# A change to a kernel

A Trainium2 kernel in Tile. Each change is traced through the code before it is run; then its result is given, and at the end why.

## The inputs

From the reference program:

~~~python
D_MODEL = 2048
BATCH = 1
SEQ = 256
DEPTH = 1
CHUNK = 64
Q_BLOCK = 128
ATT_HEADS = 4
ATT_HEAD_DIM = 128
ATT_V_DIM = 2 * ATT_HEAD_DIM
ATT_WIDTH = ATT_HEADS * ATT_V_DIM
ROPE_THETA = 10000.0
CONV_CH = D_MODEL - ATT_WIDTH
CONV_WIDTH = 31
QK_COLS = ATT_HEADS * 2 * ATT_HEAD_DIM
IN_COLS = 2 * QK_COLS + ATT_WIDTH + 2 * CONV_CH
MIX_WIDTH = ATT_WIDTH + CONV_CH
FFN_HIDDEN = int(math.ceil(8 * D_MODEL / 3 / 256) * 256)
EPS = 1e-6
LN_EPS = 1e-5
kernel_name = "hybrid_diffattn_conformerconv_block"
_drawn_inputs = setup_inputs
def setup_inputs(seed: int = 0) -> dict:
    key = jax.random.key(seed)
    ks = jax.random.split(key, 20)
    f32 = jnp.float32
    L = DEPTH
    d = ATT_HEAD_DIM
    nrm = lambda k, shape, s: jax.random.normal(k, shape, f32) * s
    return {
        "x": jax.random.normal(ks[0], (BATCH, SEQ, D_MODEL), f32),
        "norm1_g": 1.0 + nrm(ks[1], (L, D_MODEL), 0.02),
        "w_in": nrm(ks[2], (L, D_MODEL, IN_COLS), D_MODEL ** -0.5),
        "q_norm_g": 1.0 + nrm(ks[3], (L, d), 0.02),
        "k_norm_g": 1.0 + nrm(ks[4], (L, d), 0.02),
        "lambda_q1": nrm(ks[5], (L, d), 0.1),
        "lambda_k1": nrm(ks[6], (L, d), 0.1),
        "lambda_q2": nrm(ks[7], (L, d), 0.1),
        "lambda_k2": nrm(ks[8], (L, d), 0.1),
        "subln_g": 1.0 + nrm(ks[9], (L, ATT_V_DIM), 0.02),
        "conv_w": nrm(ks[10], (L, CONV_WIDTH, 1, CONV_CH), CONV_WIDTH ** -0.5),
        "conv_b": nrm(ks[11], (L, CONV_CH), 0.02),
        "conv_ln_g": 1.0 + nrm(ks[12], (L, CONV_CH), 0.02),
        "conv_ln_b": nrm(ks[13], (L, CONV_CH), 0.02),
        "w_out": nrm(ks[14], (L, MIX_WIDTH, D_MODEL), MIX_WIDTH ** -0.5),
        "norm2_g": 1.0 + nrm(ks[15], (L, D_MODEL), 0.02),
        "w_gate": nrm(ks[16], (L, D_MODEL, FFN_HIDDEN), D_MODEL ** -0.5),
        "w_up": nrm(ks[17], (L, D_MODEL, FFN_HIDDEN), D_MODEL ** -0.5),
        "w_down": nrm(ks[18], (L, FFN_HIDDEN, D_MODEL), FFN_HIDDEN ** -0.5),
    }
def setup_inputs(seed=0):
    import zlib
    import numpy as np
    out = dict(_drawn_inputs(seed))
    spreads = {}
    factors = {'norm1_g': 2.857,
     'q_norm_g': 5.88,
     'k_norm_g': 5.66,
     'lambda_k2': 3.823,
     'subln_g': 5.333,
     'conv_b': 3.369,
     'conv_ln_g': 6.362,
     'conv_ln_b': 7.004,
     'norm2_g': 4.373}
    for name, (base, spread) in spreads.items():
        noise = np.random.default_rng([zlib.crc32(name.encode()), seed]).standard_normal(out[name].shape)
        drawn = base * np.exp(spread * noise) if base else spread * noise
        out[name] = __import__('jax').numpy.asarray(drawn.astype(out[name].dtype))
    for name, factor in factors.items():
        out[name] = (out[name] * factor).astype(out[name].dtype)
    return out
~~~

## The kernel

This version passes the check below.

~~~python
import math
from collections import deque
from contextlib import ExitStack
import numpy as np
import concourse.bass as bass
import concourse.tile as tile
from concourse import mybir
from concourse.masks import make_identity
from concourse._compat import with_exitstack
F32 = mybir.dt.float32
F32R = mybir.dt.float32r
AF = mybir.ActivationFunctionType
ALU = mybir.AluOpType
AX = mybir.AxisListType
P = 128
D = 2048
S = 256
NM = S // P
CHUNK = 64
H = 4
DH = 128
E = 2 * DH
CC = 1024
NCT = CC // P
W = 31
FF = 5632
KD = D // P
N = 512
EPS = 1e-6
LN_EPS = 1e-5
LAMBDA_INIT = 0.8 - 0.6 * math.exp(0.0)
THETA = 10000.0
MASKED = -3.0e38
ROWS = (("norm1_g", "g1", KD), ("norm2_g", "g2", KD), ("subln_g", "sg", 2),
        ("conv_b", "cb", NCT), ("conv_ln_g", "lg", NCT), ("conv_ln_b", "lb", NCT))
VECS = ("q_norm_g", "k_norm_g", "lambda_q1", "lambda_k1", "lambda_q2", "lambda_k2")
NR = sum(n for _, _, n in ROWS)
AT = {key: sum(n for _, _, n in ROWS[:i]) for i, (_, key, _) in enumerate(ROWS)}
NK = 2
WARM = (14, 5)
XPARTS = (range(0, 2), range(2, 4), range(4, 8), range(8, 12), range(12, 16))
CONV_BLOCKS = (1, 1, 2, 2, 2)
DEBUG = 1
AHEAD = 3
RAW_BUFS = 5
AUX = 4
HL_BUFS = 4
KTILE_US = 1.29
TAP_US = 0.396
CHAIN_US = 0.127
LO_US = 0.568
FGROUPS = (6, 5)
def rope_constants():
    inv = np.float32(THETA) ** (-np.arange(0, DH, 2, dtype=np.float32) / np.float32(DH))
    ang = np.arange(S, dtype=np.float32)[:, None] * inv[None, :].astype(np.float32)
    c, s = np.cos(ang), np.sin(ang)
    return np.ascontiguousarray(
        np.stack([np.concatenate([c, c], -1), np.concatenate([-s, s], -1)], 1).astype(np.float32)
    )
@with_exitstack
def tile_block(
    ctx: ExitStack,
    tc: tile.TileContext,
    x, w_in, conv_w, w_out, w_gate, w_up, w_down, gains, vecs, rope, out,
):
    nc = tc.nc
    PSUM = bass.MemoryType.PSUM
    act, dve, pool, pe, sp = nc.scalar, nc.vector, nc.gpsimd, nc.tensor, nc.sync
    const = ctx.enter_context(tc.tile_pool(name="const", bufs=1))
    lhs = ctx.enter_context(tc.tile_pool(name="lhs", bufs=KD))
    wp = ctx.enter_context(tc.tile_pool(name="wp", bufs=4))
    small = ctx.enter_context(tc.tile_pool(name="small", bufs=4))
    prestack = ExitStack()
    pre = prestack.enter_context(tc.tile_pool(name="pre", bufs=2))
    acc_ps = ctx.enter_context(tc.tile_pool(name="acc", bufs=4, space=PSUM))
    aux_ps = ctx.enter_context(tc.tile_pool(name="aux", bufs=AUX, space=PSUM))
    h = [const.tile([P, D], F32, tag=f"h{m}", name=f"h{m}") for m in range(NM)]
    ident = const.tile([P, P], F32, tag="ident", name="ident")
    make_identity(nc, ident)
    neghalf = const.tile([P, 8], F32, tag="neghalf", name="neghalf")
    pool.memset(neghalf, -0.5)
    def warm_up(n):
        warm = aux_ps.tile([P, N], F32, tag="aux", name="ps_warm")
        for _ in range(n):
            pe.transpose(warm[:, :P], ident, ident)
    warm_up(WARM[0])
    rows = const.tile([NR, P], F32, tag="rows", name="rows")
    act.dma_start(out=rows, in_=gains)
    act.copy(small.tile([P, 8], F32, tag="rsq", name="first"), neghalf)
    cols = const.tile([P, NR], F32, tag="cols", name="cols")
    def gain_columns():
        ps = aux_ps.tile([P, N], F32, tag="aux", name="ps_cols")
        pe.transpose(ps[:, :NR], rows, ident[:NR, :NR])
        act.copy(cols, ps[:, :NR])
    def col(key, k):
        return cols[:, AT[key] + k : AT[key] + k + 1]
    cw = const.tile([P, NCT, W], F32, tag="cw", name="cw")
    gcs = {}
    neg_lam = const.tile([P, 1], F32, tag="neg_lam", name="neg_lam")
    cw_rows = [pre.tile([W, N], F32, tag="va", name="cw_rows") for _ in range(CC // N)]
    rt = pre.tile([P, NM, 2, DH], F32, tag="vb", name="rt")
    gb = pre.tile([P, 2, DH], F32, tag="p1", name="gb")
    lamv = pre.tile([P, 4, DH], F32, tag="vc", name="lamv")
    def late_loads():
      for i in range(CC // N):
        sp.dma_start(out=cw_rows[i], in_=conv_w.rearrange("o w i c -> (o w i) c")[:, i * N : (i + 1) * N])
      for t, v in ((gb, vecs[:2]), (lamv, vecs[2:])):
        sp.dma_start(out=t, in_=v.rearrange("(o v) d -> o v d", o=1).to_broadcast(list(t.shape)))
      sp.dma_start(out=rt, in_=rope.rearrange("(m p) c d -> p m c d", p=P))
    def late_constants():
        late_loads()
        yield from lag(4)
        pw = aux_ps.tile([P, N], F32, tag="aux", name="ps_cw")
        for ct in range(NCT):
            pe.transpose(pw[:, ct * W : (ct + 1) * W], cw_rows[ct * P // N][:, ct * P % N : ct * P % N + P], ident[:W, :W])
        act.copy(cw.rearrange("p c w -> p (c w)"), pw[:, : NCT * W])
        while not normed:
            yield
        yield from lag(16)
        pool.tensor_scalar(cols[:, AT["sg"] : AT["sg"] + 2], cols[:, AT["sg"] : AT["sg"] + 2],
                           1.0 - LAMBDA_INIT, 0.0, ALU.mult, ALU.add)
        pool.tensor_scalar(gb[:, 0, :], gb[:, 0, :], 1.0 / math.sqrt(DH), 0.0, ALU.mult, ALU.add)
        hd = DH // 2
        for i, key in enumerate("qk"):
            for m in range(NM):
                t = const.tile([P, 2, DH], F32, tag=f"gcs{key}{m}", name=f"gcs{key}{m}")
                pool.tensor_tensor(t[:, 0, :], rt[:, m, 0, :], gb[:, i, :], ALU.mult)
                pool.tensor_tensor(t[:, 1, :hd], rt[:, m, 1, :hd], gb[:, i, hd:], ALU.mult)
                pool.tensor_tensor(t[:, 1, hd:], rt[:, m, 1, hd:], gb[:, i, :hd], ALU.mult)
                gcs[key, m] = t
        lp = pre.tile([P, 2, DH], F32, tag="att", name="lp")
        for i in range(2):
            pool.tensor_tensor(lp[:, i, :], lamv[:, 2 * i, :], lamv[:, 2 * i + 1, :], ALU.mult)
        yield from lag(4)
        dve.tensor_reduce(ls, lp, AX.X, ALU.add)
    ls = const.tile([P, 2], F32, tag="ls", name="ls")
    def negative_lambda():
        le = const.tile([P, 2], F32, tag="le", name="le")
        act.activation(le, ls, AF.Exp)
        pool.tensor_tensor(neg_lam, le[:, 1:2], le[:, 0:1], ALU.subtract)
        pool.tensor_scalar(neg_lam, neg_lam, 1.0, -LAMBDA_INIT, ALU.mult, ALU.add)
    def rsqrt_mean(dst, ss, n, eps):
        k = dst.shape[-1]
        t = small.tile([P, 8], F32, tag="rsq", name="rsq")
        pool.tensor_scalar(t[:, :k], ss, 1.0 / n, eps, ALU.mult, ALU.add)
        pool.tensor_tensor(dst, t[:, :k], neghalf[:, :k], ALU.pow)
    def lhs_pair(pfx, k):
        hi = lhs.tile([P, S], F32R, tag="lhi", name=f"{pfx}hi{k}")
        lo = lhs.tile([P, S], F32R, tag="llo", name=f"{pfx}lo{k}")
        return hi, lo
    def split_scaled(pair, src, scale):
        hi, lo = pair
        act.activation(hi, src, AF.Copy, scale=scale)
        dve.scalar_tensor_tensor(lo, src, scale, hi.bitcast(F32), ALU.mult, ALU.subtract)
    running = []
    def start(gen):
        running.append(gen)
    def resume():
        for g in list(running):
            if next(g, StopIteration) is StopIteration:
                running.remove(g)
    def lag(n):
        for _ in range(n):
            yield
    held = [0]
    def room(n, hold=0):
        while held[0] + n > AUX:
            yield
        held[0] += hold
    side = []
    credit = [0.0]
    turn = [0]
    def spend(us):
        credit[0] -= us
    def run_side():
        credit[0] = min(credit[0] + KTILE_US, KTILE_US)
        while side and credit[0] > 0:
            side_step()
    def side_step():
        two = side[:2]
        turn[0] += 1
        q = two[turn[0] % len(two)]
        spend(TAP_US if len(two) > 1 else TAP_US + CHAIN_US)
        q.popleft()()
        if not q:
            side.remove(q)
    chunks = []
    before = {}
    def block(w, cols, ks, xs, done=None, bkey=None, first=True, last=True, spare=False, cuts=()):
        ks = list(ks)
        cols = [(cols, N)] if isinstance(cols, int) else cols
        width = sum(n for _, n in cols)
        bkey = bkey if bkey is not None else ("b", len(chunks))
        i = 0
        cuts = list(cuts)
        while i < len(ks):
            part = ks[i : i + (cuts.pop(0) if cuts else NK * N // width)]
            i += len(part)
            chunks.append(dict(w=w, k0=part[0], nk=len(part), cols=cols, width=width, xs=xs, bkey=bkey,
                               first=part[0] == ks[0] and first, last=last and i == len(ks),
                               done=done if i == len(ks) else None, spare=spare))
    def split_chunk(w, k0, nk, cols, width, **_):
        view = lambda t: t.rearrange("p (k n) -> p k n", n=width)[:, :nk]
        raw = view(wp.tile([P, NK * N], F32, tag="raw", name="raw", bufs=RAW_BUFS))
        o = 0
        for c, n in cols:
            sp.dma_start(out=raw[:, :, o : o + n],
                         in_=w[k0 * P : (k0 + nk) * P, c : c + n].rearrange("(k p) n -> p k n", p=P))
            o += n
        hi = view(wp.tile([P, NK * N], F32R, tag="whi", name="whi", bufs=HL_BUFS))
        lo = view(wp.tile([P, NK * N], F32R, tag="wlo", name="wlo", bufs=HL_BUFS))
        act.copy(hi, raw)
        dve.tensor_tensor(lo, raw, hi.bitcast(F32), ALU.subtract)
        spend(LO_US * nk * width / N)
        return hi, lo
    def operand(xs, k):
        while (pair := xs(k)) is None:
            if DEBUG: print("late", k, len(side))
            while side:
                side_step()
            resume()
        return pair
    now=[0]
    def ev(*a):
        print('EV',now[0],*a,'held',held[0],'side',sum(len(q) for q in side))
    accs = {}
    def multiply(c, hi, lo):
        key = c["bkey"]
        if c["first"]:
            if c["spare"]:
                while held[0] + NM > AUX:
                    resume()
                held[0] += NM
                accs[key] = [aux_ps.tile([P, N], F32, tag="aux", name="acc") for _ in range(NM)]
            else:
                accs[key] = [acc_ps.tile([P, N], F32, tag="acc", name="acc") for _ in range(NM)]
        width = c["width"]
        ps = [t[:, :width] for t in accs[key]]
        nk = c["nk"]
        for j in range(nk):
            xhi, xlo = operand(c["xs"], c["k0"] + j)
            for m in range(NM):
                ms = slice(m * P, (m + 1) * P)
                pe.matmul(ps[m], xhi[:, ms], hi[:, j, :], start=c["first"] and j == 0, stop=False)
                pe.matmul(ps[m], xlo[:, ms], hi[:, j, :], start=False, stop=False)
        resume()
        run_side()
        for m in range(NM):
            ms = slice(m * P, (m + 1) * P)
            for j in range(nk):
                xhi, _ = operand(c["xs"], c["k0"] + j)
                pe.matmul(ps[m], xhi[:, ms], lo[:, j, :], start=False, stop=c["last"] and j == nk - 1)
        resume()
        run_side()
        if c["done"]:
            start(c["done"](ps))
    def run_chunks():
        ready = deque()
        n = len(chunks)
        i = 0
        for t in range(n):
            while i < min(n, t + 1 + lead(t)):
                if i in before:
                    before[i]()
                ready.append(split_chunk(**chunks[i]))
                i += 1
            now[0]=t
            multiply(chunks[t], *ready.popleft())
        while running:
            resume()
    xT = {}
    rstd1 = [const.tile([P, 1], F32, tag=f"rstd1_{m}", name=f"rstd1_{m}") for m in range(NM)]
    ss1 = [small.tile([P, D // N], F32, tag=f"ss1_{m}", name=f"ss1_{m}", bufs=1) for m in range(NM)]
    def square_sum(src, accum, **kw):
        junk = pre.tile([P, N], F32, tag="junk", name="junk", bufs=1)
        act.activation(junk[:, : src.shape[-1]], src, AF.Square, accum_out=accum, **kw)
    def x_load(ks):
        cs = slice(ks[0] * P, (ks[-1] + 1) * P)
        for m in range(NM):
            sp.dma_start(out=h[m][:, cs], in_=x[m * P : (m + 1) * P, cs])
    def x_part(ks):
        for k in ks:
            ps = aux_ps.tile([P, N], F32, tag="aux", name="ps_x")
            for m in range(NM):
                pe.transpose(ps[:, m * P : (m + 1) * P], h[m][:, k * P : (k + 1) * P], ident)
            xT[k] = lhs_pair("x", k)
            split_scaled(xT[k], ps[:, :S], col("g1", k))
    def x_rest():
        c = 0
        for part in XPARTS[1:]:
            x_part(part)
            yield
            yield
            if part[-1] % (N // P) == N // P - 1:
                for m in range(NM):
                    square_sum(h[m][:, c * N : (c + 1) * N], ss1[m][:, c : c + 1])
                c += 1
        for m in range(NM):
            ss = small.tile([P, 1], F32, tag="ss1", name="ss1")
            dve.tensor_reduce(ss, ss1[m], AX.X, ALU.add)
            rsqrt_mean(rstd1[m], ss, D, EPS)
        yield
        normed.append(True)
    normed = []
    NB = N // P
    HN = N // 2
    upad = [pre.tile([P, NB, S + W - 1], F32, tag=f"upad{b}", name=f"upad{b}", bufs=1) for b in range(CC // N)]
    for b in range(CC // N):
        pool.memset(upad[b][:, :, : W - 1], 0.0)
    y = pre.tile([P, NCT, S], F32, tag="y", name="y", bufs=1)
    def glu_done(c0, nc_, ps):
        ev('glu_done',c0)
        w = nc_ * P
        while not normed:
            yield
        yield
        sig = []
        for m in range(NM):
            sig.append(pre.tile([P, HN], F32, tag="p1", name="sig"))
            act.activation(sig[m][:, :w], ps[m][:, :w], AF.Sigmoid, scale=rstd1[m])
        yield from lag(2)
        us = []
        for m in range(NM):
            u = pre.tile([P, HN], F32, tag="wt", name="u", bufs=4)
            dve.scalar_tensor_tensor(u[:, :w], ps[m][:, w:], rstd1[m], sig[m][:, :w], ALU.mult, ALU.mult)
            us.append(u)
        spend(0.25)
        yield from lag(3)
        yield from room(1)
        pt = aux_ps.tile([P, 2, S], F32, tag="aux", name="ps_u")
        for j in range(nc_):
            for m in range(NM):
                pe.transpose(pt[:, j, m * P : (m + 1) * P], us[m][:, j * P : (j + 1) * P], ident)
        act.copy(upad[c0 // NB][:, c0 % NB : c0 % NB + nc_, W - 1 :], pt[:, :nc_])
        yield
        cts = range(c0, c0 + nc_)
        for ct in cts:
            act.activation(y[:, ct, :], upad[ct // NB][:, ct % NB, :S], AF.Identity,
                           bias=col("cb", ct), scale=cw[:, ct, :1])
            side.append(deque((lambda k=k, ct=ct: tap(k, ct)) for k in range(1, W)))
    def tap(k, ct):
        src = upad[ct // NB][:, ct % NB, k : k + S]
        wk = cw[:, ct, k : k + 1]
        dve.scalar_tensor_tensor(y[:, ct, :], src, wk, y[:, ct, :], ALU.mult, ALU.add)
        if k == W - 1:
            tapped[ct // NB] += 1
            if tapped[ct // NB] == NB:
                start(conv_back(ct // NB))
    tapped = [0, 0]
    ytok = {}
    stats = [small.tile([P, 2, dve.BN_STATS_DIM], F32, tag=f"stats{m}", name=f"stats{m}", bufs=1) for m in range(NM)]
    mixc = {}
    mixa = {}
    def conv_back(b):
        ev('conv_back',b)
        pts = []
        yield from room(2, 2)
        for m in range(NM):
            pt = aux_ps.tile([P, N], F32, tag="aux", name="ps_y")
            for i in range(NB):
                pe.transpose(pt[:, i * P : (i + 1) * P], y[:, b * NB + i, m * P : (m + 1) * P], ident)
            pts.append(pt)
        yield
        for m in range(NM):
            dve.bn_stats(stats[m][:, b, :], pts[m])
            yt = upad[b].rearrange("p c s -> p (c s)")[:, m * N : (m + 1) * N]
            act.copy(yt, pts[m])
            ytok[m, b] = yt
        held[0] -= 2
        spend(0.3)
        if b == 0:
            return
        yield
        lnr, lnb = [], []
        for m in range(NM):
            mv = small.tile([P, 2], F32, tag="mv", name="mv")
            dve.bn_aggr(mv, stats[m].rearrange("p a b -> p (a b)"))
            r = small.tile([P, 1], F32, tag="lnr", name="lnr")
            rsqrt_mean(r, mv[:, 1:2], 1.0, LN_EPS)
            nmr = small.tile([P, 1], F32, tag="lnb", name="lnb")
            pool.tensor_tensor(nmr, mv[:, 0:1], r, ALU.mult)
            pool.tensor_scalar(nmr, nmr, -1.0, 0.0, ALU.mult, ALU.add)
            lnr.append(r)
            lnb.append(nmr)
        yield
        yield
        for b in range(2):
            for m in range(NM):
                act.activation(ytok[m, b], ytok[m, b], AF.Identity, bias=lnb[m], scale=lnr[m])
            yield
        for b in range(2):
            for t in range(NB // 2):
                yield from room(1)
                pt = aux_ps.tile([P, 2, S], F32, tag="aux", name="ps_ln")
                for j in range(2):
                    i = 2 * t + j
                    for m in range(NM):
                        pe.transpose(pt[:, j, m * P : (m + 1) * P], ytok[m, b][:, i * P : (i + 1) * P], ident)
                for j in range(2):
                    ct = b * NB + 2 * t + j
                    z = pre.tile([P, S], F32, tag="z", name="z")
                    act.activation(z, pt[:, j, :], AF.Silu, bias=col("lb", ct), scale=col("lg", ct))
                    hi = pre.tile([P, S], F32R, tag="mchi", name=f"mchi{ct}", bufs=NCT)
                    lo = pre.tile([P, S], F32R, tag="mclo", name=f"mclo{ct}", bufs=NCT)
                    act.copy(hi, z)
                    dve.tensor_tensor(lo, z, hi.bitcast(F32), ALU.subtract)
                    mixc[ct] = (hi, lo)
                    ev('mixc',ct)
                spend(0.7)
                yield
    v_sb = [pre.tile([P, H * E], F32, tag=f"v{m}", name=f"v{m}", bufs=1) for m in range(NM)]
    qkT = {key: pre.tile([P, 2 * H, S], F32, tag=f"{key}T", name=f"{key}T", bufs=1) for key in "qk"}
    def qk_done(key, b, ps):
        ev('qk_done',key,b)
        for m in range(NM):
            yield
            start(qk_rows(key, b, m, ps[m]))
            yield
        if key == "q":
            while not all((k, b, m) in placed for k in "qk" for m in range(NM)):
                yield
            if b == 0:
                negative_lambda()
            for hd in (2 * b, 2 * b + 1):
                start(attend_scores(hd))
                yield from lag(4)
    placed = set()
    def qk_rows(key, b, m, ps):
        G = N // DH
        ss = small.tile([P, G], F32, tag="ssq", name="ssq")
        for j in range(G):
            square_sum(ps[:, j * DH : (j + 1) * DH], ss[:, j : j + 1], scale=rstd1[m])
        f = small.tile([P, G], F32, tag="fq", name="fq")
        rsqrt_mean(f, ss, DH, EPS)
        pool.tensor_scalar(f, f, rstd1[m], 0.0, ALU.mult, ALU.add)
        yield from lag(2)
        qn = pre.tile([P, G, DH], F32, tag="va", name="qn")
        for j in range(G):
            act.activation(qn[:, j, :], ps[:, j * DH : (j + 1) * DH], AF.Copy, scale=f[:, j : j + 1])
        yield from lag(2)
        t1 = pre.tile([P, G, DH], F32, tag="vb", name="t1")
        t2 = pre.tile([P, G, DH], F32, tag="vc", name="t2")
        tab = gcs[key, m]
        hd = DH // 2
        bc = lambda ap, n: ap.unsqueeze(1).to_broadcast([P, G, n])
        dve.tensor_tensor(t1, qn, bc(tab[:, 0, :], DH), ALU.mult)
        dve.tensor_tensor(t2[:, :, :hd], qn[:, :, hd:], bc(tab[:, 1, :hd], hd), ALU.mult)
        dve.tensor_tensor(t2[:, :, hd:], qn[:, :, :hd], bc(tab[:, 1, hd:], hd), ALU.mult)
        dve.tensor_tensor(t1, t1, t2, ALU.add)
        spend(1.65)
        yield from lag(4)
        yield from room(1)
        pt = aux_ps.tile([P, G, P], F32, tag="aux", name="ps_qk")
        for j in range(G):
            pe.transpose(pt[:, j, :], t1[:, j, :], ident)
        act.copy(qkT[key][:, b * G : (b + 1) * G, m * P : (m + 1) * P], pt)
        placed.add((key, b, m))
    wTs = {}
    def attend_scores(hd):
        scs = []
        yield
        yield from room(2, 2)
        for m in range(NM):
            L = (m + 1) * P
            sc = aux_ps.tile([P, 2, S], F32, tag="aux", name="ps_s")
            for c in range(2):
                g = 2 * hd + c
                pe.matmul(sc[:, c, :L], qkT["q"][:, g, m * P : (m + 1) * P], qkT["k"][:, g, :L],
                          start=True, stop=True)
            scs.append(sc)
        yield from lag(2)
        nmxs, prs, sms = [], [], []
        for m in range(NM):
            L = (m + 1) * P
            sc = scs[m]
            dve.memset(sc[:CHUNK, :, L - CHUNK : L], MASKED)
            nmx = small.tile([P, 2], F32, tag="nmx", name="nmx")
            dve.tensor_reduce(nmx, sc[:, :, :L], AX.X, ALU.max, negate=True)
            nmxs.append(nmx)
        spend(0.1)
        yield from lag(3)
        for m in range(NM):
            L = (m + 1) * P
            pr = pre.tile([P, 2, S], F32, tag="pr", name="pr", bufs=4)
            sm = small.tile([P, 2], F32, tag="sm", name="sm")
            for c in range(2):
                act.activation(pr[:, c, :L], scs[m][:, c, :L], AF.Exp, bias=nmxs[m][:, c : c + 1],
                               accum_out=sm[:, c : c + 1])
            prs.append(pr)
            sms.append(sm)
        held[0] -= 2
        yield from lag(2)
        rs, a1s = [], []
        for m in range(NM):
            r = small.tile([P, 2], F32, tag="r", name="r")
            dve.reciprocal(r, sms[m])
            a1 = small.tile([P, 1], F32, tag="a1", name="a1")
            pool.tensor_tensor(a1, r[:, 1:2], neg_lam, ALU.mult)
            rs.append(r)
            a1s.append(a1)
        spend(0.3)
        yield from lag(2)
        p1s = []
        for m in range(NM):
            L = (m + 1) * P
            p1 = pre.tile([P, S], F32, tag="p1", name="p1")
            act.activation(p1[:, :L], prs[m][:, 1, :L], AF.Copy, scale=a1s[m])
            p1s.append(p1)
        yield from lag(2)
        wts = []
        for m in range(NM):
            L = (m + 1) * P
            wt = pre.tile([P, S], F32, tag="wt", name="wt", bufs=4)
            dve.scalar_tensor_tensor(wt[:, :L], prs[m][:, 0, :L], rs[m][:, 0:1], p1s[m][:, :L], ALU.mult, ALU.add)
            wts.append(wt)
        spend(0.4)
        yield from lag(4)
        yield from room(1)
        pt = aux_ps.tile([P, 3, P], F32, tag="aux", name="ps_wt")
        pe.transpose(pt[:, 0, :], wts[0][:, :P], ident)
        pe.transpose(pt[:, 1, :], wts[1][:, :P], ident)
        pe.transpose(pt[:, 2, :], wts[1][:, P:], ident)
        wT = qkT["q"][:, 2 * hd : 2 * hd + 2, :].rearrange("p g s -> p (g s)")[:, : 3 * P].rearrange("p (k s) -> p k s", k=3)
        act.copy(wT, pt)
        wTs[hd] = wT
        ev('wT',hd)
    def v_done(b, ps):
        ev('v_done',b)
        yield
        for m in range(NM):
            act.activation(v_sb[m][:, b * N : (b + 1) * N], ps[m], AF.Copy, scale=rstd1[m])
        yield
        for hd in (2 * b, 2 * b + 1):
            start(attend_values(hd))
            yield
    def attend_values(hd):
        while hd not in wTs:
            yield
        wT = wTs.pop(hd)
        ev('av start',hd)
        rs, atts = [], []
        yield from room(1, 1)
        o = aux_ps.tile([P, NM, E], F32, tag="aux", name="ps_o")
        for m in range(NM):
            for k in range(m + 1):
                pe.matmul(o[:, m, :], wT[:, (0 if m == 0 else 1 + k), :], v_sb[k][:, hd * E : (hd + 1) * E],
                          start=k == 0, stop=k == m)
        yield
        for m in range(NM):
            ss = small.tile([P, 1], F32, tag="sso", name="sso")
            square_sum(o[:, m, :], ss)
            r = small.tile([P, 1], F32, tag="ro", name="ro")
            rsqrt_mean(r, ss, E, EPS)
            rs.append(r)
        yield
        yield
        for m in range(NM):
            at_ = pre.tile([P, E], F32, tag="att", name="att")
            act.activation(at_, o[:, m, :], AF.Copy, scale=rs[m])
            atts.append(at_)
        held[0] -= 1
        yield
        yield from room(1)
        pt = aux_ps.tile([P, 2, S], F32, tag="aux", name="ps_at")
        for e in range(2):
            for m in range(NM):
                pe.transpose(pt[:, e, m * P : (m + 1) * P], atts[m][:, e * P : (e + 1) * P], ident)
        for e in range(2):
            mixa[2 * hd + e] = lhs_pair("a", 2 * hd + e) if hd >= 2 else tuple(
                pre.tile([P, S], F32R, tag=t, name=t, bufs=4) for t in ("mahi", "malo"))
            split_scaled(mixa[2 * hd + e], pt[:, e, :], col("sg", e))
            ev('mixa',2*hd+e)
        spend(-0.9)
    hT = {}
    ss2 = [const.tile([P, 4], F32, tag=f"ss2_{m}", name=f"ss2_{m}") for m in range(NM)]
    rstd2 = [const.tile([P, 1], F32, tag=f"rstd2_{m}", name=f"rstd2_{m}") for m in range(NM)]
    def out_done(n, ps):
        ev('out_done',n)
        cs = slice(n * N, (n + 1) * N)
        for m in range(NM):
            dve.tensor_tensor(h[m][:, cs], h[m][:, cs], ps[m], ALU.add)
        if n == 2:
            held[0] -= NM
        yield
        for t in range(N // P):
            k = n * (N // P) + t
            yield from room(1)
            pt = aux_ps.tile([P, N], F32, tag="aux", name="ps_h")
            for m in range(NM):
                pe.transpose(pt[:, m * P : (m + 1) * P], h[m][:, k * P : (k + 1) * P], ident)
            hT[k] = lhs_pair("h", k)
            split_scaled(hT[k], pt[:, :S], col("g2", k))
            if t % 2:
                yield
        for m in range(NM):
            square_sum(h[m][:, cs], ss2[m][:, n : n + 1])
        if n == D // N - 1:
            yield
            for m in range(NM):
                ss = small.tile([P, 1], F32, tag="ssh", name="ssh")
                dve.tensor_reduce(ss, ss2[m], AX.X, ALU.add)
                rsqrt_mean(rstd2[m], ss, D, EPS)
            yield
            yield
            prestack.close()
            ffn["pool"] = ctx.enter_context(tc.tile_pool(name="ffn", bufs=1))
    ffn = {}
    actT = {}
    sil = {}
    def silu_done(ps):
        yield
        for m in range(NM):
            sil[m] = ffn["pool"].tile([P, N], F32, tag="sil", name="sil", bufs=4)
            act.activation(sil[m], ps[m], AF.Silu, scale=rstd2[m])
    def up_done(j, ps):
        fp = ffn["pool"]
        yield
        aa = []
        for m in range(NM):
            a = fp.tile([P, N], F32, tag="a", name="a", bufs=4)
            dve.scalar_tensor_tensor(a, ps[m], rstd2[m], sil[m], ALU.mult, ALU.mult)
            aa.append(a)
        yield
        for t in range(N // P // 2):
            pt = aux_ps.tile([P, 2, S], F32, tag="aux", name="ps_a")
            for i in range(2):
                for m in range(NM):
                    c = (2 * t + i) * P
                    pe.transpose(pt[:, i, m * P : (m + 1) * P], aa[m][:, c : c + P], ident)
            hi = fp.tile([P, 2, S], F32R, tag="ahi", name="ahi", bufs=FGROUPS[0] * 2)
            lo = fp.tile([P, 2, S], F32R, tag="alo", name="alo", bufs=FGROUPS[0] * 2)
            act.copy(hi, pt)
            dve.tensor_tensor(lo, pt, hi.bitcast(F32), ALU.subtract)
            for i in range(2):
                actT[j * (N // P) + 2 * t + i] = (hi[:, i, :], lo[:, i, :])
            yield
    def down_done(g, n, ps):
        cs = slice(n * N, (n + 1) * N)
        for m in range(NM):
            dve.tensor_tensor(h[m][:, cs], h[m][:, cs], ps[m], ALU.add)
            if g == len(FGROUPS) - 1:
                sp.dma_start(out=out[m * P : (m + 1) * P, cs], in_=h[m][:, cs])
        yield
    QC, KC, VC, AC, GC = 0, 1024, 2048, 3072, 4096
    fx, fh, fa = xT.get, hT.get, actT.get
    fm = lambda k: mixa.get(k) if k < 8 else mixc.get(k - 8)
    c0 = 0
    for nc_ in CONV_BLOCKS:
        block(w_in, [(GC + c0 * P, nc_ * P), (AC + c0 * P, nc_ * P)], range(KD), fx,
              lambda ps, c0=c0, nc_=nc_: glu_done(c0, nc_, ps), cuts=[len(p) for p in XPARTS] if c0 == 0 else ())
        c0 += nc_
    for b in range(2):
        block(w_in, KC + b * N, range(KD), fx, lambda ps, b=b: qk_done("k", b, ps))
        block(w_in, QC + b * N, range(KD), fx, lambda ps, b=b: qk_done("q", b, ps))
    for b in range(2):
        block(w_in, VC + b * N, range(KD), fx, lambda ps, b=b: v_done(b, ps))
    for ks, first, last in ((range(0, 4), True, False), (range(4, 8), False, False), (range(8, 16), False, True)):
        for n in range(3):
            block(w_out, n * N, ks, fm, (lambda ps, n=n: out_done(n, ps)) if last else None,
                  bkey=("o", n), first=first, last=last, spare=n == 2)
    block(w_out, 3 * N, range(16), fm, lambda ps: out_done(3, ps))
    j0 = 0
    for g, nb in enumerate(FGROUPS):
        for j in range(j0, j0 + nb):
            block(w_gate, j * N, range(KD), fh, silu_done)
            block(w_up, j * N, range(KD), fh, lambda ps, j=j: up_done(j, ps))
        for n in range(D // N):
            block(w_down, n * N, range(j0 * 4, (j0 + nb) * 4), fa, lambda ps, g=g, n=n: down_done(g, n, ps))
        j0 += nb
    lead = lambda t: 1 if t < len(XPARTS) else AHEAD
    for c, part in enumerate(XPARTS):
        before[c] = lambda part=part: x_load(part)
    before[0] = lambda: (x_load(XPARTS[0]), gain_columns(), x_part(XPARTS[0]), warm_up(WARM[1]), start(x_rest()))
    before[len(XPARTS)] = lambda: start(late_constants())
    run_chunks()
_FLAT = {"x": (S, D), "w_in": (D, 5120), "conv_w": (1, W, 1, CC), "w_out": (D, D), "w_gate": (D, FF),
         "w_up": (D, FF), "w_down": (FF, D)}
def kernel(**inputs):
    import concourse.bacc as _bacc
    from concourse.bass_utils import run_bass_kernel_spmd as _run
    nc = _bacc.Bacc("TRN2", target_bir_lowering=False, num_devices=1)
    arrays, args = {}, []
    given = {name: np.asarray(inputs[name]).reshape(shape) for name, shape in _FLAT.items()}
    given["gains"] = np.concatenate([np.asarray(inputs[name]).reshape(n, P) for name, _, n in ROWS])
    given["vecs"] = np.concatenate([np.asarray(inputs[name]).reshape(1, DH) for name in VECS])
    given["rope"] = rope_constants()
    for name, a in given.items():
        a = np.ascontiguousarray(a)
        arrays[f"in_{name}_dram"] = a
        args.append(nc.dram_tensor(f"in_{name}_dram", a.shape, mybir.dt.from_np(a.dtype), kind="ExternalInput").ap())
    args.append(nc.dram_tensor("out_0_dram", (S, D), F32, kind="ExternalOutput").ap())
    with tile.TileContext(nc) as tc, tc.manual_schedule():
        tile_block(tc, *args)
    r = _run(nc, [arrays], core_ids=[0])
    return np.asarray(r.results[0]["out_0_dram"]).reshape(1, S, D)
~~~

## The check

Each version is built for the chip and then run in the instruction-level simulator with its race detector on. The run must end, and the outputs must be finite and agree with the reference within bounds. A version can fail by a data race, a semaphore race, a deadlock, NaN or inf, wrong values, a read of memory that it has not written, or a refusal by the build. The simulator fills memory that was never written with NaN and refuses most reads of bytes that still belong to an earlier tile. Tile gives a tile its slot at its first write; tiles of one tag take their slots in the order in which the code first writes them, while other ready work may be reordered; a deadlock over slots is found when the kernel is built. The race detector takes semaphore waits and drains, with what follows from them, as order. Queue order serves between TensorE's matmuls and transposes, except in the row-tile case below; on another engine it does not order a compute instruction's write after an earlier compute instruction's read, whatever the distance. It also counts as data races, when nothing orders them, two engines on one PSUM bank and 32-partition quadrant, reads included; two matmuls from different row tiles of one tiling mode into one bank and quadrant; and two Pool instructions in which different Q7 cores both read or both write the same 16 partitions, the cores being counted from each operand's start partition. A wait on an engine's compute instruction covers its earlier compute instructions. Most reads of SBUF or PSUM bytes last written under another tensor's name are refused, padding included.

## Change 1, to the kernel above

~~~diff
--- before.py
+++ after.py
@@ -99,7 +99,7 @@
     neg_lam = const.tile([P, 1], F32, tag="neg_lam", name="neg_lam")
     cw_rows = [pre.tile([W, N], F32, tag="va", name="cw_rows") for _ in range(CC // N)]
     rt = pre.tile([P, NM, 2, DH], F32, tag="vb", name="rt")
-    gb = pre.tile([P, 2, DH], F32, tag="p1", name="gb")
+    gb = pre.tile([P, 2, DH], F32, tag="att", name="gb", bufs=4)
     lamv = pre.tile([P, 4, DH], F32, tag="vc", name="lamv")
     def late_loads():
       for i in range(CC // N):
@@ -117,9 +117,8 @@
         while not normed:
             yield
         yield from lag(16)
-        pool.tensor_scalar(cols[:, AT["sg"] : AT["sg"] + 2], cols[:, AT["sg"] : AT["sg"] + 2],
-                           1.0 - LAMBDA_INIT, 0.0, ALU.mult, ALU.add)
-        pool.tensor_scalar(gb[:, 0, :], gb[:, 0, :], 1.0 / math.sqrt(DH), 0.0, ALU.mult, ALU.add)
+        act.mul(cols[:, AT["sg"] : AT["sg"] + 2], cols[:, AT["sg"] : AT["sg"] + 2], 1.0 - LAMBDA_INIT)
+        act.mul(gb[:, 0, :], gb[:, 0, :], 1.0 / math.sqrt(DH))
         hd = DH // 2
         for i, key in enumerate("qk"):
             for m in range(NM):
@@ -128,7 +127,7 @@
                 pool.tensor_tensor(t[:, 1, :hd], rt[:, m, 1, :hd], gb[:, i, hd:], ALU.mult)
                 pool.tensor_tensor(t[:, 1, hd:], rt[:, m, 1, hd:], gb[:, i, :hd], ALU.mult)
                 gcs[key, m] = t
-        lp = pre.tile([P, 2, DH], F32, tag="att", name="lp")
+        lp = pre.tile([P, 2, DH], F32, tag="att", name="lp", bufs=4)
         for i in range(2):
             pool.tensor_tensor(lp[:, i, :], lamv[:, 2 * i, :], lamv[:, 2 * i + 1, :], ALU.mult)
         yield from lag(4)
@@ -398,7 +397,7 @@
                         pe.transpose(pt[:, j, m * P : (m + 1) * P], ytok[m, b][:, i * P : (i + 1) * P], ident)
                 for j in range(2):
                     ct = b * NB + 2 * t + j
-                    z = pre.tile([P, S], F32, tag="z", name="z")
+                    z = pre.tile([P, S], F32, tag="p1", name="z")
                     act.activation(z, pt[:, j, :], AF.Silu, bias=col("lb", ct), scale=col("lg", ct))
                     hi = pre.tile([P, S], F32R, tag="mchi", name=f"mchi{ct}", bufs=NCT)
                     lo = pre.tile([P, S], F32R, tag="mclo", name=f"mclo{ct}", bufs=NCT)
@@ -555,7 +554,7 @@
         yield
         yield
         for m in range(NM):
-            at_ = pre.tile([P, E], F32, tag="att", name="att")
+            at_ = pre.tile([P, E], F32, tag="att", name="att", bufs=4)
             act.activation(at_, o[:, m, :], AF.Copy, scale=rs[m])
             atts.append(at_)
         held[0] -= 1
~~~

### Trace

1. The diff by hunk.
 - `gb` moves from tag `p1` to tag `att`, with `bufs=4`.
 - Two `pool.tensor_scalar` multiplies, on `cols[:, sg]` and `gb[:, 0, :]`, become `act.mul`.
 - `lp` keeps tag `att`, now `bufs=4`.
 - `z` moves from tag `z` (pool default 2) to tag `p1` (2).
 - `at_` keeps tag `att`, now `bufs=4`.
 No shapes, indices, lags or `room` counts change.

2. Space. `gb` and `lp` are 2*128*4 = 1024 bytes per partition, `at_` is 256*4 = 1024, `z` is 1024, `sig` and `p1` are 1024. Tag `z` gives back 2*1024 and `att` gains 2*1024. The growth of `pre` is zero. All three `att` calls carry 4 and all `p1` calls (`sig`, `p1`, `z`) take the default 2, so no tag has two depths.

3. `act.mul` legality. Each is output, input and a Python constant, on fp32 SBUF, in place: [128, 2] at column `AT["sg"]` = 32, and [128, 128]. The Trainium skill's ScalarE page lists multiplying by a constant among that engine's work. The old form was x*c + 0.0 in fp32, and the affine here is x*c with the same c (0.8 and 1/sqrt(128)). The values agree to fp32 rounding, far inside any bound that could matter.

4. Who orders those two multiplies? `cols` is written by `act.copy(cols, ps[:, :NR])` in `gain_columns`, before chunk 0. The readers of columns 32 and 33 are `split_scaled(..., col("sg", e))` on ACT and DVE, late in attention. `gb` is written by `sp.dma_start` in `late_loads`, at the first resume of `late_constants`; then `act.mul` rewrites row 0, and Pool reads both rows for `gcs`. Pool used to order itself against its own write; now ACT writes and Pool reads. Every access goes through tile views, so Tile records the read-after-write and emits the ACT wait in front of Pool. The ACT read of `cols` after an ACT write is recorded likewise. Row 1 of `gb` comes straight from the DMA under the same name. No unordered pair is left.

5. Does the shift of `gb` into `att` block anything? First writes on `att`: `gb`, `lp`, then `at_` two per head, eight in all. Slots 0 and 1 hold `gb` and `lp`; heads fill 2 and 3, then 0 and 1. `gb` is released after the last `gcs` product, `lp` after `dve.tensor_reduce(ls, lp, ...)`. Both precede the scores, since `negative_lambda` reads `ls` and `attend_values` needs `wTs`. With four slots where there were two, `at_` waits no longer than before, even with `gb` as a new tenant.

6. Tag `p1`: first writes are now ten `sig` tiles (five blocks times two), then `p1` pairs for heads 0 to 3, with eight `z` tiles in the order `conv_back(1)` reaches them. The `sig` pairs: sig0 and sig1 take both slots, with readers u0 and u1 two lags later. Formerly `gb` stood in one slot, written in chunk 4 and read by Pool only after `lag(16)`, while block 0's sig0 and sig1 came right after `normed`. sig1 then had to wait for a reader coded later, with chunk splits on ACT and DVE between. That could be scheduled, since `gb`'s multiply and its readers are on Pool, whose work goes on while the first write on ACT is blocked. The new form relieves that point.

7. Question: can a `z` fall between a head's `p1s` and its `wts`, and does that close a cycle? Suppose head 0 has written both p1 tiles, and `conv_back` codes z for ct 0 before head 0's `wt`. That z waits for a p1 tile, whose reader is `dve.scalar_tensor_tensor(wt, prs, rs, p1s, ...)`. Its operands `prs`, `rs`, `p1s` all come from earlier code. Neither `lo` nor `hi` of that z is an input of `wt`. So `wt` is ready and may be scheduled ahead of the blocked z and its dependants; z then gets the slot.

8. Could `wt` be held by something behind z? Its tag has 4 slots, earlier held by `u` tiles (transposed into `ps_u`) or by the pair two heads back. `wt[2]` needs the transposes of `wt[0]` into `ps_wt`, an `aux` tile. A cycle needs `ps_wt[0]` coded after the blocked `ps_ln`, yet `p1[2]` coded before z. Head 2 starts from `qk_done("q", 1)`, two blocks of 8 chunks (32 resumes) after head 0 starts, and head 0's chain to `ps_wt` is some 16 lags plus `room` waits. So `ps_wt[0]` precedes `p1[2]`. Heads 1 and 3 stand likewise.

9. The reverse case: a head's p1 coded after z. It waits for z's readers, `act.copy(hi, z)` and `dve.tensor_tensor(lo, z, ...)`. `mchi` and `mclo` have 8 slots for 8 tiles, so neither waits for a slot. z itself needs `ps_ln`, an `aux` bank possibly held by `sc`. `sc` is freed by the Exp into `pr` (4 slots, two per head), so only heads 2 and 3 wait, on `wt` of heads 0 and 1, again long before. `held` counts are untouched, so AUX still bounds the held banks. No ring forms.

10. Stale bytes in the shared slots. `p1` for m = 0 writes `[:, :128]` and its `wt` reads `[:, :128]`; `sig` writes and reads `[:, :w]`; `z` is written full width by the Silu and read full width. `lp` gets both halves before the reduce, `gb` and `at_` are written whole. No reader reaches another tenant's bytes.

11. PSUM and side effects. `z` still reads `pt[:, j, :]` on ACT alone; no bank gains another engine. ACT gains two short instructions between chunk copies, which changes timing only. Pool loses two instructions, whose waits (DMA of `gb`, ACT write of `cols`) move to ACT through the same tracking.

12. Weighing. The riskiest new access is the Silu write of `z` into a `p1` slot whose reader may be coded later. It closes on the `wt` line, whose operands are all produced before, and on `mchi`/`mclo` with `bufs=NCT`. A residual doubt is slot order in the builder. The forecast is that the version passes.

Verdict before the run: it passes the check (chance of passing: 86 in 100).

### Result

The version passed the check.

## Why change 1 passed

A near version deadlocked:

~~~text
DeadlockException: Deadlock detected!
Tile sig_485 (needed by I-486, InstActivation from kernel.py::319) is waiting for a slot of tag 'p1' of pool 'pre' (bufs=2); all of that tag's slots are held by gb_112, sig_483.
Tile raw_655 (needed by I-656, InstDMACopy from kernel.py::206) is waiting for a slot of tag 'raw' (without tag= or offset=, a tile's tag is its name) of pool 'wp' (bufs=5); all of that tag's slots are held by raw_487, raw_532, raw_563, raw_602, raw_630.
If the tiles on a line above must be live at the same time, raise bufs= for their tag or give some of them another tag.
  line 691, in kernel: with tile.TileContext(nc) as tc, tc.manual_schedule():
~~~

From that version to this one:

~~~diff
--- before.py
+++ after.py
@@ -100,5 +100,5 @@
     cw_rows = [pre.tile([W, N], F32, tag="va", name="cw_rows") for _ in range(CC // N)]
     rt = pre.tile([P, NM, 2, DH], F32, tag="vb", name="rt")
-    gb = pre.tile([P, 2, DH], F32, tag="p1", name="gb")
+    gb = pre.tile([P, 2, DH], F32, tag="att", name="gb", bufs=4)
     lamv = pre.tile([P, 4, DH], F32, tag="vc", name="lamv")
     def late_loads():
~~~

The riskiest place is block 0's `sig` pair on tag `p1`, two slots, with `gb` still live.

In `glu_done` the sigmoids come one yield after `normed`. In `late_constants` the new `act.mul(gb[:, 0, :], ...)` comes after `lag(16)`, so later on ACT. The near version kept `gb` in `p1`. Its message says `sig_485` needs a slot while `gb_112` and `sig_483` hold both.

The release of `gb` needs Pool's `gcs` products, which need that `act.mul`. Likely it stands behind the blocked sigmoid on ACT; the message does not name it. The second line fits: `raw_655` finds all five `raw` slots held, whose `act.copy(hi, raw)` likely also queue behind the sigmoid on ACT.

The printed version differs only in `tag="att", name="gb", bufs=4`. `p1` then has both slots free for the first pair, so ACT reaches the multiply. In `att`, `gb` and `lp` take two slots and head 0's `at_` pair the others.

The original kernel also kept `gb` in `p1`, but its multiply ran on Pool, so nothing behind the sigmoid on ACT was needed to free `gb`.

The deciding rule, a slot waited for by work that its release stands behind, comes from the message and code.

On a chip. No chip run of this version is shown, and a pass in the simulator leaves that open.

The trace in hindsight. The forecast was right. Step 6 decided it, by seeing that the second `sig` had to wait for `gb`, but it missed that the move of the multiply to ACT makes that wait a ring.

Step 11 is false: "which changes timing only". With those instructions on ACT, the release of `gb` depends on ACT's order, and in `p1` that deadlocked.

Step 7 rests on a guess, that `wt` "may be scheduled ahead of the blocked z". A data-ready `act.mul` likely did not overtake a blocked sigmoid, and DVE's `lo` for `z` is coded before that `wt`. The pass settles that no such ring arises in this build; it does not show overtaking.

The counts of steps 2, 6 and 8 recount correctly: 1024 bytes, ten `sig` tiles, 32 resumes, 16 lags.

To carry over. When an instruction on a tile is moved to another engine, check whether that engine's earlier work waits for a slot which that tile holds, since the tile's release may now stand behind that wait.
